# A change to a kernel

A Trainium2 kernel in raw Bass. Each change is traced through the code before it is run; then its result is given, and at the end why.

## The inputs

From the reference program:

~~~python
D_MODEL = 1024
BATCH = 1
SEQ = 1024
DEPTH = 1
GRID_W = 64
CTX_LEN = 256
HEAD_DIM = 64
A_HEADS = 8
A_KV_HEADS = 2
A_WINDOW = 128
A_BLOCK = 128
B_HEADS = 8
NA_MAX_KH = 8
NA_KW = 16
NA_ROW_BLOCK = 2
A_WIDTH = A_HEADS * HEAD_DIM
A_KV_WIDTH = A_KV_HEADS * HEAD_DIM
B_WIDTH = B_HEADS * HEAD_DIM
MIX_WIDTH = A_WIDTH + B_WIDTH
IN_COLS = A_WIDTH + 2 * A_KV_WIDTH + 3 * B_WIDTH
FFN_HIDDEN = -(-8 * D_MODEL // (3 * 256)) * 256
N_MOD = 6
ROPE_BASE = 10000.0
EPS = 1e-6
CHUNK = 64
D_MIX = D_MODEL
D_A = D_MIX // 2
D_B = D_MIX - D_A
A_HEADS_2 = 4
A_HEAD_DIM = D_A // A_HEADS_2
B_HEADS_2 = 4
B_DK = D_B // 2
B_DV = D_B
B_HEAD_K = B_DK // B_HEADS_2
B_HEAD_V = B_DV // B_HEADS_2
B_GATE_RANK = 16
B_GATE_TAU = 16.0
D_FF = 4 * D_MODEL
D_IN = 2 * D_A + 2 * B_DK + 2 * B_DV + B_GATE_RANK
_drawn_inputs = setup_inputs
def setup_inputs(seed=0):
    out = dict(first_inputs(seed))
    for name, value in second_inputs(seed + 1).items():
        if name != "x":
            out[name + "_2"] = value
    return out
def setup_inputs(seed=0):
    import zlib
    import numpy as np
    out = dict(_drawn_inputs(seed))
    spreads = {}
    factors = {'norm1_g': 4.218,
     'qn_a': 8.0,
     'kn_a': 8.0,
     'sink_a': 8.0,
     'qn_b': 8.0,
     'kn_b': 8.0,
     'rpb_b': 8.0,
     'on_a': 3.521,
     'on_b': 3.519,
     'norm2_g': 2.826,
     'gmlp_ln_g_2': 19.262,
     'gmlp_ln_b_2': 45.446,
     'gla_out_g_2': 10.122,
     'gmlp_bs_2': 8.0,
     'gmlp_out_g_2': 6.361,
     'post_mix_g_2': 2.957,
     'pre_ff_g_2': 2.773,
     'post_ff_g_2': 3.1}
    for name, (base, spread) in spreads.items():
        noise = np.random.default_rng([zlib.crc32(name.encode()), seed]).standard_normal(out[name].shape)
        drawn = base * np.exp(spread * noise) if base else spread * noise
        out[name] = __import__('jax').numpy.asarray(drawn.astype(out[name].dtype))
    for name, factor in factors.items():
        out[name] = (out[name] * factor).astype(out[name].dtype)
    return out
~~~

## The kernel

This version passes the check below. Parts that the changes do not touch are left out, as marked.

~~~python
from contextlib import ExitStack
import numpy as np
import concourse.bass as bass
from concourse import mybir
F32 = mybir.dt.float32
F32R = mybir.dt.float32r
ALU = mybir.AluOpType
ACT = mybir.ActivationFunctionType
AX_X = mybir.AxisListType.X
ds = bass.ds
P = 128
D = 1024
S = 1024
CTX = 256
NT = S // P
# ... lines 16 to 38 left out
def program(nc, t, out):
# ... lines 40 to 129 left out
    with ctx:
# ... lines 131 to 218 left out
        def norm_tile(pool, j, before, width, groups=1):
# ... lines 220 to 245 left out
        def turn_tile(pe, j, b, before, bank0=4, step=2):
# ... lines 247 to 255 left out
        def turned_hi(act, j, b, before, bank0=4, at=0, step=2):
# ... lines 257 to 259 left out
        def turned_lo(dve, j, b, before, bank0=4, at=0, step=2):
            dve.wait_ge(th_done, before + j + 1)
            dve.tensor_tensor(tile_cols(ht_lo, j + at), turned(b, bank0, step), tile_cols(ht_hi, j + at).bitcast(F32), ALU.subtract).then_inc(tl_done, 1)
        def norms_pool(pool, n, before, width, groups=1, shift=None, shifts=0):
# ... lines 264 to 274 left out
        def turn_act(act, n, before, used, at=0):
# ... lines 276 to 280 left out
        def turn_dve(dve, n, before, source, gain, shifted=False, at=0):
# ... lines 282 to 377 left out
        def heads_dve(dve, panel, before, p_next, tiles, t0, d0, sq0, n, mods=None):
# ... lines 379 to 1070 left out
        def seven(tag, n, kinds, w_up, w_down, rows_at, t_at, act_at, s_at, side_at, tiny_at, first=None):
# ... lines 1072 to 1147 left out
            def root_row(pool, j):
                pool.wait_ge(f.sq, f0.sq + j + 1)
                pool.tensor_scalar(sq_ms[:, j:j + 1], sq_sum[:, j:j + 1], 1.0 / D, EPS, ALU.mult, ALU.add).then_inc(f.ms, 1)
                pool.wait_ge(f.ms, f0.ms + j + 1)
                pool.tensor_tensor(sq_rs[:, j:j + 1], sq_ms[:, j:j + 1], neg_half[:, 0:1], ALU.pow).then_inc(f.rs, 1)
# ... lines 1153 to 1222 left out
            def weight_sum(dve, q, i):
                a11, a12, a21, a22 = w_block(q, 0, 0), w_block(q, 1, 0), w_block(q, 0, 1), w_block(q, 1, 1)
                if i == 0:
                    dve.wait_ge(f.w_in[q % 2], f0.w_in[q % 2] + 16 * (q // 2 + 1))
                    if q:
                        dve.wait_ge(f.w_lo, f0.w_lo + 7 * (q - 1) + 4)
                    out, x, y, op = w_s1[:, :, :], a21, a22, ALU.add
                elif i == 1:
                    dve.wait_ge(f.w_sum, f0.w_sum + 4 * q + 1)
                    out, x, y, op = w_s2[:, :, :], w_s1[:, :, :], a11, ALU.subtract
                elif i == 2:
                    dve.wait_ge(f.w_sum, f0.w_sum + 4 * q + 1)
                    out, x, y, op = a21, a11, a21, ALU.subtract
                else:
                    dve.wait_ge(f.w_sum, f0.w_sum + 4 * q + 2)
                    dve.wait_ge(f.w_lo, f0.w_lo + 7 * q + 2)
                    out, x, y, op = a12, a12, w_s2[:, :, :], ALU.subtract
                dve.tensor_tensor(out, x, y, op).then_inc(f.w_sum, 1)
# ... lines 1241 to 1348 left out
            def tick_dve(dve, q, b):
                for i in {P2: (0,), P6: (1,), P5: (2,), P7: (3, 4), P3: (5,), P4: (6,)}.get(b, ()):
                    join(dve, q, i)
                if q + 1 < Q:
                    weight_lo(dve, q + 1, b)
                    if b in (P1, P2, P6, P5):
                        weight_sum(dve, q + 1, {P1: 0, P2: 1, P6: 2, P5: 3}[b])
# ... lines 1356 to 1535 left out
            f.square_row, f.root_row = square_row, root_row
            f.turn_row, f.turn_block, f.row_hi, f.row_lo, f.block_hi, f.block_lo = turn_row, turn_block, row_hi, row_lo, block_hi, block_lo
            f.mix_first, f.mix_second, f.mix_third = mix_first, mix_second, mix_third
            f.load, f.weight_hi, f.weight_lo, f.weight_sum, f.product = load, weight_hi, weight_lo, weight_sum, product
# ... lines 1540 to 1597 left out
        f1 = seven("swiglu", CH1, "gu", ("w_gate", "w_up"), "w_down", k_off, (nat, nat + 16384, k_off + 32768),
                   (k_off + 8192, k_off), k_off + 16384, units(ht, 14, 24, 26, 28, 30), head_gain_at)
        def first_weights_act(act, f, before, behind):
            act.wait_ge(dense_done, before)
            for b in (P1, P2, P6, P5):
                f.weight_hi(act, 0, b)
        def first_weights_dve(dve, f):
            for i in range(3):
                f.weight_sum(dve, 0, i)
            f.weight_lo(dve, 0, P1)
            f.weight_lo(dve, 0, P2)
            f.weight_sum(dve, 0, 3)
            f.weight_lo(dve, 0, P6)
            f.weight_lo(dve, 0, P5)
        OUT_COL = [0, 1, 2, 3, 1, 0]
        OUT_PART = [(0, 0), (1, 0), (2, 0), (3, 0), (2, 4), (3, 4), (4, 4), (5, 4)]
        OUT_STAGE = [out_raw, stage, stage_x, stage, stage, stage_x]
        OUT_LANDED = {1: weights_landed(P_O + 1), 2: (w_landed_2, 64), 3: weights_landed(P_O + 3), 4: weights_landed(P_O + 4),
                      5: (w_landed_2, 80)}
        OUT_FREE = {3: D_O + 8, 4: D_O + 20, 5: D_O + 24}
        OUT_END = D_O + 32
        def out_w(x):
            return (out_hi0[:, :], out_lo0[:, :]) if x == 0 else (w_hi[:, x % 2, :], w_lo[:, x % 2, :])
        def out_load(sp, x):
            sp.dma_start(OUT_STAGE[x][:, :].rearrange("p (k n) -> p k n", k=KT),
                         panel_of(t["w_out"], OUT_COL[x] * PN)).then_inc(OUT_LANDED[x][0], 16)
        def out_split_hi(act, x):
            act.wait_ge(*OUT_LANDED[x])
            if x in OUT_FREE:
                act.wait_ge(dense_done, OUT_FREE[x])
            act.activation(out_w(x)[0], OUT_STAGE[x][:, :], ACT.Copy).then_inc(w_hi_done, 1)
        def out_split_lo(dve, x):
            dve.wait_ge(w_hi_done, P_O + x + 1)
            dve.tensor_tensor(out_w(x)[1], OUT_STAGE[x][:, :], out_w(x)[0].bitcast(F32), ALU.subtract).then_inc(w_lo_done, 1)
        def out_bank(h, i):
            return ps[:, 4 + i if h < 2 else i, 0:PN]
        def out_tile(pe, h, i):
            x, first = OUT_PART[h]
            if i == 0:
                pe.wait_ge(w_lo_done, P_O + x + 1)
            if h == 2:
                pe.wait_ge(tl_done, T_O + NT)
            else:
                pe.wait_ge(tl_done, T_O + first + i + 1)
                pe.wait_ge(dense_evac, D_O + 4 * h + i + 1 - 4)
            wh, wl = (w.rearrange("p (k n) -> p k n", k=KT) for w in out_w(x))
            for k in range(KT):
                a, b = (s[:, k, (first + i) * P:(first + i + 1) * P] for s in (ht_hi, ht_lo))
                pe.matmul(out_bank(h, i), a, wh[:, k, :], start=(k == 0), stop=False)
                pe.matmul(out_bank(h, i), a, wl[:, k, :], start=False, stop=False)
                mm = pe.matmul(out_bank(h, i), b, wh[:, k, :], start=False, stop=(k == KT - 1))
            mm.then_inc(dense_done, 1)
        def merge_sp(sp):
            def x_row(j):
                sp.wait_ge(xn_done, T_O + j + 1)
                sp.dma_start(q_nat[:, j, :], t["x"][0, j * P:(j + 1) * P, :]).then_inc(x_in[j], 16)
            def x1_row(j):
                sp.wait_ge(merged, (12 if j < 4 else 24) + j + 1)
                sp.dma_start(x1_dram[j * P:(j + 1) * P, :], q_nat[:, j, :]).then_inc(x1_stored, 16)
            sp.dma_start(mod_2[:, 0, :], mod_dram[0].partition_broadcast(P)).then_inc(g1_in, 16)
            out_load(sp, 1)
            for j in range(4):
                x_row(j)
            out_load(sp, 2)
            sp.wait_ge(w_lo_done, P_O + 2)
            out_load(sp, 3)
            for j in range(1, 3):
                sp.dma_start(mod_2[:, j, :], mod_dram[j].partition_broadcast(P)).then_inc(mod2_in, 16)
            sp.wait_ge(tr_done, T_O + NT)
            sp.dma_start(norm2[:, :], t["norm2_g"][0].partition_broadcast(P)).then_inc(norm2_in, 16)
            for j in range(4, NT):
                x_row(j)
            sp.wait_ge(w_lo_done, P_O + 4)
            out_load(sp, 5)
            out_load(sp, 4)
            for j in range(4):
                x1_row(j)
            sp.wait_ge(w_lo_done, P_O + 5)
            f1.load(sp, 0)
            sp.wait_ge(w_lo_done, P_O + 6)
            f1.load(sp, 1)
            for j in range(4, NT):
# ... lines 1680 to 1686 stand in the diff
        def merge_pe(pe):
            for h in range(8):
                for i in range(4):
                    out_tile(pe, h, i)
                    if (h, i) in OUT_TURN:
                        out_turn(pe, OUT_TURN[h, i])
                    if (h, i) in OUT_ROW:
                        f1.turn_row(pe, OUT_ROW[h, i])
            blocks_pe(pe, f1, OUT_END)
        def merge_act(act):
            def square(j):
                act.wait_ge(merged, (12 if j < 4 else 24) + j + 1)
                f1.square_row(act, j, q_nat[:, j, :])
            def row(j):
                act.wait_ge(dense_done, D_O + 16)
                f1.row_hi(act, j)
            out_hi(act, 1)
            sum_b(act, NT - 1)
            out_hi(act, 2)
            out_split_hi(act, 1)
            out_hi(act, 3)
            out_hi(act, 4)
            out_hi(act, 5)
            out_split_hi(act, 2)
            out_hi(act, 6)
            out_hi(act, 7)
            out_split_hi(act, 3)
            for j in range(4):
                square(j)
            row(0)
            out_split_hi(act, 4)
            row(1)
            row(2)
            out_split_hi(act, 5)
            row(3)
            act.wait_ge(dense_done, D_O + 28)
            for b in (P1, P2, P6, P5):
                f1.weight_hi(act, 0, b)
                if b == P2:
                    square(4)
            for j in range(5, NT):
                square(j)
            act.wait_ge(dense_done, OUT_END)
            act.wait_ge(x1_stored, 16 * NT)
            blocks_act(act, f1)
        def merge_dve(dve):
            def merge(h, i):
                x, first = OUT_PART[h]
                n, j = 4 * h + i, first + i
                cols = slice(OUT_COL[x] * PN, (OUT_COL[x] + 1) * PN)
                dve.wait_ge(dense_done, D_O + n + 1)
                if n == 0:
                    dve.wait_ge(g1_in, 16)
                if n >= 2:
                    dve.wait_ge(merged, n - 1)
                dve.tensor_tensor(tmp[:, n % 2, :], out_bank(h, i), mod_2[:, 0, cols], ALU.mult).then_inc(dense_evac, 1)
                dve.wait_ge(dense_evac, D_O + n + 1)
                if h in (0, 4):
                    dve.wait_ge(x_in[j], 32)
                dve.tensor_tensor(q_nat[:, j, cols], q_nat[:, j, cols], tmp[:, n % 2, :], ALU.add).then_inc(merged, 1)
            def modulate(k):
                if k == 0:
                    dve.wait_ge(gain2_done, 1)
                    dve.wait_ge(tr_done, T_O + NT)
                    dve.wait_ge(dense_done, D_O + 4)
                dve.wait_ge(f1.rs, k + 1)
                dve.wait_ge(merged, (12 if k < 4 else 24) + k + 1)
                dve.scalar_tensor_tensor(out=f1.row(k), in0=q_nat[:, k, :], scalar=f1.roots[:, k:k + 1], in1=mod_2[:, 2, :],
                                         op0=ALU.mult, op1=ALU.mult).then_inc(f1.scaled, 1)
                dve.wait_ge(f1.scaled, k + 1)
                dve.tensor_tensor(f1.row(k), f1.row(k), mod_2[:, 1, :], ALU.add).then_inc(f1.rows, 1)
            out_scale(dve, 2)
            out_lo(dve, 1)
            merge(0, 0)
            out_scale(dve, 3)
            out_lo(dve, 2)
            merge(0, 1)
            out_split_lo(dve, 1)
            out_scale(dve, 4)
            out_lo(dve, 3)
            merge(0, 2)
            out_scale(dve, 5)
            out_lo(dve, 4)
            merge(0, 3)
            out_scale(dve, 6)
            out_lo(dve, 5)
            merge(1, 0)
            out_scale(dve, 7)
            out_lo(dve, 6)
            merge(1, 1)
            out_split_lo(dve, 2)
            out_lo(dve, 7)
            merge(1, 2)
            merge(1, 3)
            out_split_lo(dve, 3)
            dve.wait_ge(mod2_in, 32)
            dve.wait_ge(norm2_in, 16)
            dve.scalar_tensor_tensor(out=mod_2[:, 2, :], in0=mod_2[:, 2, :], scalar=1.0, in1=norm2[:, :],
                                     op0=ALU.add, op1=ALU.mult).then_inc(gain2_done, 1)
            for h in (2, 3):
                for i in range(4):
                    merge(h, i)
            for i in range(3):
                modulate(i)
                merge(4, i)
            f1.row_lo(dve, 0)
            merge(4, 3)
            modulate(3)
            merge(5, 0)
            out_split_lo(dve, 4)
            merge(5, 1)
            f1.row_lo(dve, 1)
# ... lines 1799 to 1806 stand in the diff
            f1.row_lo(dve, 3)
            merge(6, 2)
            merge(6, 3)
            merge(7, 0)
            f1.weight_lo(dve, 0, P1)
# ... lines 1812 to 1818 stand in the diff
            modulate(5)
            f1.mix_first(dve, 0)
            merge(7, 3)
            modulate(6)
            f1.mix_first(dve, 1)
            modulate(7)
            f1.mix_first(dve, 2)
            f1.mix_first(dve, 3)
            blocks_dve(dve, f1)
        x2_dram = nc.dram_tensor("x2_dram", [S, D], F32, kind="Internal").ap()
        g2 = at("g2", [D], F32, k_off + 2048 * 16)
        gain_z = at("gain_z", [D], F32, k_off + 2048 * 18)
        x1_part = [at(f"x1_part{i}", [512], F32, x) for i, x in enumerate([rope_at, rope_at + 2048, hsq_at] + units(k_off, 15, 11, 12, 13, 14))]
        x1_in = [sem(f"x1_in{i}") for i in range(8)]
        g2_in, x2_step, x2_done, x2_last = sem("g2_in"), sem("x2_step"), sem("x2_done"), sem("x2_last")
        z0_raw = at("z0_raw", [2048], F32, k_off)
        z0_hi = at("z0_hi", [2048], F32R, k_off + 8192)
        z0_lo = at("z0_lo", [2048], F32R, k_off + 2048 * 20)
        N1 = CH1
        def x2_part(m):
            j, h = m % 4 + (4 if m // 4 in (1, 2) else 0), 1 if m < 8 else 0
            return j, h, f1.y[:, j, 512 * h:512 * (h + 1)]
        def load_x1(sp, m):
            j, h, _ = x2_part(m)
            if m >= 8:
                sp.wait_ge(x2_done, m - 7)
            sp.dma_start(x1_part[m % 8][:, :], x1_dram[j * P:(j + 1) * P, 512 * h:512 * (h + 1)]).then_inc(x1_in[m % 8], 16)
        def x2_ready(eng, j):
            if j < 4:
                eng.wait_ge(x2_done, 11 + j + 1)
            else:
                eng.wait_ge(x2_last, 2 * (j - 4) + 2)
        def swiglu_sp(sp):
            f1.up_sp(sp)
            def beside(sp, s):
                if s == N1 + 1:
                    sp.dma_start(g2[:, :], mod_dram[3].partition_broadcast(P)).then_inc(g2_in, 16)
                    sp.dma_start(gain_z[:, :], t["pre_mix_g_2"][0].partition_broadcast(P)).then_inc(gz_in, 16)
                if s == 2 * N1 + 4:
                    load_weights(sp, P_Z, panel_of(t["w_in_2"], Z_FROM[0] * PN), z0_raw[:, :].rearrange("p (k n) -> p k n", k=KT))
                for first, at_step in ((0, 3 * N1 + 3), (4, 3 * N1 + 6), (8, 5 * N1 + 2), (12, 6 * N1 + 1)):
                    if s == at_step:
                        for m in range(first, first + 4):
                            load_x1(sp, m)
            f1.down_sp(sp, beside)
        def swiglu_pool(pool):
            for j in range(NT):
                norm_tile(pool, j, T_Z, D)
        def swiglu_pe(pe):
            f1.down_pe(pe)
            pe.wait_ge(f1.y_add, 24)
            for j in range(4):
                turn_tile(pe, j, j % 2, T_Z, 0)
                f1.tail_pe(pe, j)
            pe.wait_ge(x2_last, 1)
            for j in rows_pe(pe, P_Z, 0, NT, T_Z, D_Z, bank_of=upper_bank, weights=(z0_hi, z0_lo)):
                if j < 4:
                    turn_tile(pe, j + 4, j % 2, T_Z, 0)
                if j < 3:
                    pe.wait_ge(x2_last, 2 * (j + 1) + 1)
        def swiglu_act(act):
            def beside(act, s):
                if s == 3 * N1 + 4:
                    act.wait_ge(*weights_landed(P_Z))
                    act.activation(z0_hi[:, :], z0_raw[:, :], ACT.Copy).then_inc(w_hi_done, 1)
                if 6 * N1 + 4 <= s < 6 * N1 + 8:
                    summed(s - 6 * N1 - 4)
                if s == 6 * N1 + 8:
                    turned_hi(act, 0, 0, T_Z, 0)
            def summed(j):
                x2_ready(act, j)
                sum_tile(act, j, T_Z, f1.y[:, j, :])
            f1.down_act(act, beside)
            for j in range(1, NT):
                turned_hi(act, j, j % 2, T_Z, 0)
                if j < 5:
                    summed(j + 3)
        def swiglu_dve(dve):
            def finish(m):
                j, h, part = x2_part(m)
# ... lines 1899 to 2379 left out
        def leave_pool(pool):
            for j in range(NT + 2):
# ... lines 2382 to 2386 left out
                if j >= 2:
                    f2.root_row(pool, j - 2)
# ... lines 2389 to 2625 left out
~~~

## The check

Each version is built for the chip and then run in the instruction-level simulator with its race detector on. The run must end, and the outputs must be finite and agree with the reference within bounds. A version can fail by a data race, a semaphore race, a deadlock, NaN or inf, wrong values, a read of memory that it has not written, or a refusal by the build. The simulator fills memory that was never written with NaN and refuses most reads of bytes that still belong to an earlier tile. The race detector takes semaphore waits and drains, with what follows from them, as order. Queue order serves between TensorE's matmuls and transposes, except in the row-tile case below; on another engine it does not order a compute instruction's write after an earlier compute instruction's read, whatever the distance. It also counts as data races, when nothing orders them, two engines on one PSUM bank and 32-partition quadrant, reads included; two matmuls from different row tiles of one tiling mode into one bank and quadrant; and two Pool instructions in which different Q7 cores both read or both write the same 16 partitions, the cores being counted from each operand's start partition. A wait on an engine's compute instruction covers its earlier compute instructions. Most reads of SBUF or PSUM bytes last written under another tensor's name are refused, padding included.

## Change 1, to the kernel above

~~~diff
--- before.py
+++ after.py
@@ -1680,7 +1680,12 @@
                 x1_row(j)
         def merge_pool(pool):
             norm_tile(pool, NT - 1, T_O, AW, 2)
-            for j in range(NT):
+            for i in range(3):
+                f1.weight_sum(pool, 0, i)
+            for j in range(4):
+                f1.root_row(pool, j)
+            f1.weight_sum(pool, 0, 3)
+            for j in range(4, NT):
                 f1.root_row(pool, j)
         OUT_TURN = {(0, 0): 2, (0, 1): 3, (0, 2): 4, (1, 0): 5, (1, 1): 6, (1, 2): 7}
         OUT_ROW = {(4, 2): 0, (5, 0): 1, (5, 2): 2, (6, 0): 3}
@@ -1799,8 +1804,6 @@
             merge(5, 2)
             merge(5, 3)
             f1.row_lo(dve, 2)
-            for i in range(3):
-                f1.weight_sum(dve, 0, i)
             merge(6, 0)
             out_split_lo(dve, 5)
             merge(6, 1)
@@ -1812,7 +1815,6 @@
             f1.weight_lo(dve, 0, P2)
             merge(7, 1)
             modulate(4)
-            f1.weight_sum(dve, 0, 3)
             f1.weight_lo(dve, 0, P6)
             f1.weight_lo(dve, 0, P5)
             merge(7, 2)
~~~

### Trace

1. Hunks, in order.
 - `merge_pool`: after `norm_tile(pool, NT - 1, T_O, AW, 2)`, three `f1.weight_sum(pool, 0, i)` for i = 0..2 now run, then `root_row` 0..3, then `weight_sum` 3, then `root_row` 4..7. Touched: `w_s1`, `w_s2`, blocks of weight slot 0, `f1.w_in[0]`, `f1.w_sum`, `f1.w_lo`, `f1.sq`, `f1.ms`, `f1.rs`.
 - `merge_dve` after `f1.row_lo(dve, 2)`: `weight_sum` 0..2 are removed.
 - `merge_dve` after `modulate(4)`: `weight_sum` 3 is removed.

2. Operand legality on the new engine. `weight_sum` is a `tensor_tensor` with ADD or SUBTRACT on weight blocks and `w_s1`/`w_s2`. The weight blocks are filled by DMA, and the Trainium skill's PSUM page says DMA cannot reach PSUM, so they lie in SBUF. The declarations of `w_s1` and `w_s2` are left out. If they lie in SBUF too, this elementwise add on GpSimd is likely a permitted operation, and nothing printed makes it illegal.

3. Waits of the moved code. For q = 0, i = 0: `dve.wait_ge(f.w_in[q % 2], f0.w_in[q % 2] + 16 * (q // 2 + 1))`, which is base + 16 on `w_in[0]`. The parameter is now Pool, so Pool stops there until the load of weights 0 lands. i = 1 and i = 2 need `w_sum` at base + 1, which Pool itself supplies. Who issues that load, and when?

4. The load in `merge_sp` reads:
 `sp.wait_ge(w_lo_done, P_O + 5)` then `f1.load(sp, 0)`.
 It is the only printed load of q = 0 for `f1`. The body of `load` is left out, but the wait in `weight_sum` is for this landing.

5. Who brings `w_lo_done` to P_O + 5? `out_split_lo` increments it once per x. `out_tile` waits `w_lo_done, P_O + x + 1`, so x = 4 supplies the fifth. In `merge_dve` the order is x = 1 after merge(0,1), x = 2 after merge(1,1), x = 3 after merge(1,3), x = 4 after merge(5,0), x = 5 after merge(6,0). With x = 0 before them, the count stands at P_O + 4 after x = 3, and P_O + 5 needs `out_split_lo(dve, 4)`.

6. What precedes `out_split_lo(dve, 4)` on the Vector queue?
 `for i in range(3): modulate(i); merge(4, i)`, then `f1.row_lo(dve, 0)`, `merge(4, 3)`, `modulate(3)`, `merge(5, 0)`.
 `modulate(0)` holds `dve.wait_ge(f1.rs, k + 1)`, that is `f1.rs` >= 1, and `modulate(3)` needs >= 4.

7. Who increments `f1.rs`? `root_row` ends with `.then_inc(f.rs, 1)`. Its `f1` calls in this phase are in `merge_pool`, now placed behind `weight_sum(pool, 0, 0..2)`. A wait on a queue holds everything behind it, so `root_row(0)` is not issued before `w_in[0]` reaches its value.

8. The cycle closes:
 - Pool waits for `f1.w_in[0]` before `root_row(0)`.
 - SP waits for `w_lo_done` P_O + 5 before `f1.load(sp, 0)`.
 - Vector waits for `f1.rs` 1 in `modulate(0)` before `out_split_lo(dve, 4)`.
 SP may be held even earlier, but not by anything that breaks this: `x1_row(0)` to `x1_row(3)` want `merged` 13 to 16, which merges (3,0) to (3,3) reach before `modulate(0)`. `out_load(sp, 4)` is issued ahead of that point, so the raw panel 4 is present; only its split is blocked.

9. Could another path release it? Activation's `out_split_hi(act, 4)` gives only `w_hi_done`, and it sits behind `row(0)`. `row_hi` is left out and presumably waits for rows, but it cannot supply `f1.rs`. Could the threshold on `w_in[0]` already be met? The base is `f0.w_in`, the count held before this phase, plus 16. The previous code ran these sums on Vector only after merge(5,3), well past `out_split_lo(dve, 4)`, so there the load had its trigger and Pool's `root_row` stood free. The move removes that freedom.

10. The later pieces. `weight_sum` 3 waits `f1.w_lo` base + 2, from `weight_lo` P1 and P2 on Vector after merge(7,0). Those stand before `modulate(4)`, which needs `root_row(4)` behind `weight_sum` 3. Taken alone this order is satisfiable: both `weight_lo` calls precede `modulate(4)`. The waits inside `weight_lo` are left out. These instructions are never reached.

11. Weighing. The circular wait of step 8 holds on every schedule, since each link is a queue position plus a printed semaphore wait. No new access to `w_s1` or the weight blocks is executed before it, so a race from the move cannot show first. The forecast is that the run stops with Pool, SP and Vector waiting on one another.

Verdict before the run: it deadlocks (chance of passing: 2 in 100).

### Result

The version deadlocked.

~~~text
DeadlockException: Deadlock detected!
simulate(): machine quiescent with 33 timeline(s) still parked — deadlock:
  core 0 I-15906: parked on SemWait { wait: SyncWait { sync_type: semaphore, id: 120, ant_name: Some("ff_turned"), wait_mode: sem_ge_imm, wait_value: Some(1), wait_reg: None }, receive_overhead_ns: 8 }
  core 0 I-17399: parked on SemWait { wait: SyncWait { sync_type: semaphore, id: 108, ant_name: Some("ff_rs"), wait_mode: sem_ge_imm, wait_value: Some(1), wait_reg: None }, receive_overhead_ns: 11 }
  core 0 I-8754: parked on SemWait { wait: SyncWait { sync_type: semaphore, id: 131, ant_name: Some("w_lo_done"), wait_mode: sem_ge_imm, wait_value: Some(19), wait_reg: None }, receive_overhead_ns: 0 }
  core 0 I-9228: parked on SemWait { wait: SyncWait { sync_type: semaphore, id: 157, ant_name: Some("ff_w_in0"), wait_mode: sem_ge_imm, wait_value: Some(16), wait_reg: None }, receive_overhead_ns: 35 }
[cut]
~~~

## Trying a fix

Step 8 found this cycle: ff_w_in0 at 16 is Pool's weight_sum(0), w_lo_done at 19 is SP's P_O + 5, ff_rs at 1 is modulate(0). ff_turned is likely row(0); the rest is cut. Root rows 0 to 3 must precede the Pool sums.

~~~diff
--- before.py
+++ after.py
@@ -1681,9 +1681,8 @@
         def merge_pool(pool):
             norm_tile(pool, NT - 1, T_O, AW, 2)
-            for i in range(3):
-                f1.weight_sum(pool, 0, i)
             for j in range(4):
                 f1.root_row(pool, j)
-            f1.weight_sum(pool, 0, 3)
+            for i in range(4):
+                f1.weight_sum(pool, 0, i)
             for j in range(4, NT):
                 f1.root_row(pool, j)
~~~

Root rows 0 to 3 now release modulate(0) to modulate(3), then out_split_lo(dve, 4), the load and the sums. The fourth sum wants two weight_lo calls, both ahead of modulate(4), so no new cycle closes. The remaining risk is a race on w_s1 or w_s2: Pool may start after merge(5, 0), earlier than Vector did, and their placement is left out. Chance of passing: 82 in 100.

The patched version passed the check.

The pass confirms that root rows 0 to 3 ahead of the sums break the circle, which cures the fault, and no race on `w_s1` or `w_s2` showed; the patched version was not run on a chip. All four sums stay on Pool and no wait is added. Only the change's order is given up: no sum may precede `root_row(3)`. Rows 4 to 7 still stand behind `weight_sum` 3. Reading `ff_turned` as `row(0)` rests on left-out lines. So does reading 19 as `P_O + 5`, since the value of `P_O` is not printed, and so did the try's "no new cycle closes", since the waits inside `weight_lo` are left out; the pass settles the latter.

## Why change 1 failed

The rule that decides the case is this: a wait holds everything behind it on its queue. Before the change, Pool ran its root rows with no sum ahead of them, and Vector issued the sums only after `out_split_lo(dve, 4)`. A chip would hang too: the Trainium skill's page on debugging hangs lists unsatisfiable semaphore waits as a usual cause.

The trace in hindsight. The decisive work is in steps 5 to 8. Their recounts hold: `merged` 13 to 16 come from merges (3,0) to (3,3), and x = 4 gives the fifth `w_lo_done`. Steps 2, 4, 8 and 11 rest on the left-out body of `load`, and step 9 guesses that `row_hi` "presumably waits for rows". The parked value 16 puts the base of step 9 at 0. Step 10's order was not reached in the failing run; the patched version keeps `weight_sum` 3 ahead of `root_row(4)` and passes, which bears that step out.

To carry over. When work that holds a wait moves to another engine's queue, list what now stands behind it there. Then follow each of those increments to see whether the increment that the wait needs depends on one of them; here it came from a load with its own trigger.
